# A change to a kernel

A Trainium2 kernel in Tile. Each change is traced through the code before it is run; then its result is given, and at the end why.

## The inputs

From the reference program:

~~~python
D_MODEL = 1024
BATCH = 1
SEQ = 1024
DEPTH = 2
N_MIXERS = 2
N_A = (DEPTH + N_MIXERS - 1) // N_MIXERS
N_B = DEPTH // N_MIXERS
RWKV_HEAD = 64
RWKV_HEADS = D_MODEL // RWKV_HEAD
D_DECAY_LORA = max(32, int(round(1.8 * D_MODEL ** 0.5 / 32)) * 32)
D_AAA_LORA = max(32, int(round(1.8 * D_MODEL ** 0.5 / 32)) * 32)
D_MV_LORA = max(32, int(round(1.3 * D_MODEL ** 0.5 / 32)) * 32)
D_GATE_LORA = max(32, int(round(0.6 * D_MODEL ** 0.8 / 32)) * 32)
GN_EPS = RWKV_HEAD * 1e-5
ATT_HEADS = 16
ATT_HEAD_DIM = D_MODEL // ATT_HEADS
KV_LATENT = 128
IDX_HEADS = 8
IDX_DIM = 64
TOPK_MAX = 256
TOPK_DIV = 4
Q_BLOCK = 128
DSA_PROJ = ATT_HEADS * ATT_HEAD_DIM + KV_LATENT + IDX_HEADS * IDX_DIM + IDX_DIM + IDX_HEADS
REL_BUCKETS = 32
REL_MAX_DIST = 128
FFN_HIDDEN = -(-8 * D_MODEL // (3 * 256)) * 256
DEEPNORM_ALPHA = (2 * DEPTH) ** 0.25
DEEPNORM_BETA = (8 * DEPTH) ** -0.25
LN_EPS = 1e-5
kernel_name = 'hybrid_rwkv7_dsa_deepnorm_adaln'
~~~

The reference program's inputs, by name, type and shape:

~~~text
x: float32 [1, 1024, 1024]
c: float32 [1, 1024]
ada_w: float32 [2, 1024, 6144]
ada_b: float32 [2, 6144]
ln_g: float32 [2, 2, 1024]
ln_b: float32 [2, 2, 1024]
ffn_w_in: float32 [2, 1024, 5632]
ffn_w_out: float32 [2, 2816, 1024]
rwkv_mu: float32 [1, 6, 1024]
rwkv_w_rkv: float32 [1, 3, 1024, 1024]
rwkv_w0: float32 [1, 1024]
rwkv_w1: float32 [1, 1024, 64]
rwkv_w2: float32 [1, 64, 1024]
rwkv_a0: float32 [1, 1024]
rwkv_a1: float32 [1, 1024, 64]
rwkv_a2: float32 [1, 64, 1024]
rwkv_v0: float32 [0, 1024]
rwkv_v1: float32 [0, 1024, 32]
rwkv_v2: float32 [0, 32, 1024]
rwkv_g1: float32 [1, 1024, 160]
rwkv_g2: float32 [1, 160, 1024]
rwkv_k_k: float32 [1, 1024]
rwkv_k_a: float32 [1, 1024]
rwkv_r_k: float32 [1, 16, 64]
rwkv_lnx_g: float32 [1, 1024]
rwkv_lnx_b: float32 [1, 1024]
rwkv_w_out: float32 [1, 1024, 1024]
dsa_w_in: float32 [1, 1024, 1736]
dsa_kv_norm: float32 [1, 128]
dsa_w_uk: float32 [1, 16, 64, 128]
dsa_w_uv: float32 [1, 16, 128, 64]
dsa_w_out: float32 [1, 1024, 1024]
rel_bias: float32 [32, 16]
~~~

## The kernel

This version passes the check below. Parts that the changes do not touch are left out, as marked.

~~~python
import math
from contextlib import ExitStack
import numpy as np
import concourse.bass as bass
import concourse.tile as tile
from concourse import mybir
from concourse._compat import with_exitstack
F32 = mybir.dt.float32
F32R = mybir.dt.float32r
BF16 = mybir.dt.bfloat16
I32 = mybir.dt.int32
I16 = mybir.dt.int16
AF = mybir.ActivationFunctionType
OP = mybir.AluOpType
AX = mybir.AxisListType
PSUM = bass.MemoryType.PSUM
P = 128
T = 1024
D = 1024
KT = D // P
HN = 512
NTT = HN // P
FH = 2816
FT = FH // P
KAPPA = math.exp(-0.5)
ALPHA = 4.0 ** 0.25
LN_EPS = 1e-5
GN_EPS = 64e-5
RMS_EPS = 1e-6
# ... lines 30 to 42 stand in the diff
            a[64 * e:64 * e + 64, C_SEL + ft * 32 + (ft // 4) * 2 + e] = 1.0
    s, t = p % 64, np.arange(64)
    for e in range(2):
        krow = (p // 64) != e
        a[:, C_M + e * 128:C_M + e * 128 + 64] = (s[:, None] < t[None, :]) & krow[:, None]
        a[:, C_M + e * 128 + 64:C_M + e * 128 + 128] = s[:, None] <= t[None, :]
    a[:, C_M64:C_M64 + 64] = s[:, None] > t[None, :]
    a[:, C_RST:C_RST + 64] = (t != 0)[None, :]
    a[:, C_CS:C_CS + P] = np.where(p[None, :] <= p[:, None], 0.0, LOWEST)
    a[:, C_CN:C_CN + P] = np.where(p[None, :] <= p[:, None], 0.0, NEG)
    a[0:P:32, C_E4] = 1.0
    oh = np.zeros((32, 384), np.float32)
    for i in range(384):
        n = 255 - i
        if 0 <= n <= 127:
# ... lines 58 to 62 left out
            oh[31, i] -= 1.0
    return a, oh
def dap(ap, off, dims):
    return bass.AP(tensor=ap.tensor, offset=ap.offset + off, ap=[list(d) for d in dims])
@with_exitstack
def trunk(ctx, tc, a, out):
    nc = tc.nc
    S = ctx.enter_context
    def pool(st, name, bufs=1, space=None):
        kw = {} if space is None else {"space": space}
        return st.enter_context(tc.tile_pool(name=name, bufs=bufs, reuse_waits="tile", **kw))
    cp = pool(ctx, "const")
    wp = pool(ctx, "w")
    cur = []
    def banks(st, name, **bufs):
        cur.append((pool(st, name, space=PSUM), bufs))
        st.callback(cur.pop)
    def psx(tag):
# ... lines 81 to 87 stand in the diff
    G = nc.gpsimd
    dma = nc.sync.dma_start
    def act(o, i, f=AF.Identity, **kw):
        return A.activation(o, i, f, **kw)
    def sub(eng, lo, x, hi):
        eng.tensor_tensor(lo, x, hi.bitcast(F32), op=OP.subtract)
    def hilo(hi, lo, x, eng=G):
        V.tensor_scalar(hi, x, 1.0, None, op0=OP.mult)
        sub(eng, lo, x, hi)
    def gmul(o, x, y):
        G.tensor_tensor(o, x, y, op=OP.mult)
# ... lines 99 to 105 stand in the diff
    modf = cp.tile([P, 2, 48], F32, name="modf")
    sa = ExitStack()
    banks(sa, "psA", t=2, u=1, g=2, l=3)
    with ExitStack() as st:
        p0 = pool(st, "p0")
        r1 = p0.tile([P, P], F32, name="r1")
        r2 = p0.tile([P, P], F32, name="r2")
        r3 = p0.tile([P, P], F32, name="r3")
        n = 0
        for nm in ("rwkv_mu", "rwkv_w0", "rwkv_a0", "rwkv_k_k", "rwkv_k_a", "rwkv_r_k", "rwkv_lnx_g", "rwkv_lnx_b"):
            k = 48 if nm == "rwkv_mu" else 8
            dma(r1[n:n + k, :], dap(a[nm], 0, [[P, k], [1, P]]))
            n += k
        dma(r2[0:32, :], dap(a["ln_g"], 0, [[P, 32], [1, P]]))
        dma(r2[32:64, :], dap(a["ln_b"], 0, [[P, 32], [1, P]]))
        dma(r2[64:112, :], dap(a["ada_b"], 0, [[P, 48], [1, P]]))
        dma(r3[0:48, :], dap(a["ada_b"], 6 * D, [[P, 48], [1, P]]))
# ... lines 123 to 126 left out
        pt = pst()
# ... lines 128 to 147 left out
    low = [V, V, G]
    def wst():
        return wp.tile([P, 1024], F32, tag="wst", bufs=3, name="wst")
    def split(st, n=1024, step=512):
        hi, lo = [], []
        for c in range(0, n, step):
            m = min(step, n - c)
            h_ = wp.tile([P, 512], F32R, tag="whi", bufs=6, name="whi")
            l_ = wp.tile([P, 512], F32R, tag="wlo", bufs=6, name="wlo")
# ... lines 157 to 159 left out
            hi.append(h_)
            lo.append(l_)
        return hi, lo
    def wcols(w, off, ld, ncol=P):
        st = wst()
        dma(st[:, :KT * ncol].rearrange("p (k n) -> p k n", n=ncol), dap(w, off, [[ld, P], [P * ld, KT], [1, ncol]]))
        kp = 512 // ncol
        hi, lo = split(st, KT * ncol, kp * ncol)
        v = lambda t: [t[k // kp][:, k % kp * ncol:k % kp * ncol + ncol] for k in range(KT)]
        return v(hi), v(lo)
    def wrows(w, k0, nk, col, ld):
        st = wst()
        dma(st[:, :nk * 512].rearrange("p (k n) -> p k n", n=512),
            dap(w, k0 * P * ld + col, [[ld, P], [P * ld, nk], [1, 512]]))
        hi, lo = split(st, nk * 512)
        return hi, lo
    def mm3(o, lh, ll, rh, rl, first, last):
# ... lines 177 to 187 stand in the diff
        for j in range(j0, j1):
            o = psx("l")
            for k2 in range(4):
                st = stage()
                dma(st.rearrange("p (k n) -> p k n", n=512),
                    dap(a["ada_w"], l * D * 6 * D + 2 * k2 * P * 6 * D + j * 512, [[6 * D, P], [P * 6 * D, 2], [1, 512]]))
                for i in range(2):
                    k = 2 * k2 + i
                    q = 32 * (k % 4)
                    mm(o[q:q + 32, :], csr[:, k, :], st[:, i * 512:i * 512 + 512], start=k < 4, stop=k >= 4,
                       skip_group_check=True)
                if k2 < 3:
                    yield
            pm = tmp()
            A.copy(pm, o)
            mp = pst()
            for i in range(4):
                mm(mp[:, i:i + 1], pm[:, i * P:(i + 1) * P], e4, start=i == 0, stop=True, skip_group_check=True)
            V.tensor_tensor(modf[:, l, j * 4:j * 4 + 4], mp[:, 0:4], adb[l][:, j * 4:j * 4 + 4], op=OP.add)
            yield
    def take(gen, n=1000):
# ... lines 209 to 214 stand in the diff
            st = stage()
            dma(st.rearrange("p (k n) -> p k n", n=512),
                dap(a["ada_w"], l * D * 6 * D + 2 * k2 * P * 6 * D + j * 512, [[6 * D, P], [P * 6 * D, 2], [1, 512]]))
            for i in range(2):
                k = 2 * k2 + i
                if k == 0:
                    V.tensor_scalar(acc, st[:, 0:512], csr[:, 0, 0:1], None, op0=OP.mult)
                else:
                    V.scalar_tensor_tensor(acc, st[:, i * 512:i * 512 + 512], csr[:, k, 0:1], acc, op0=OP.mult, op1=OP.add)
        mp = pst()
        for i in range(4):
            mm(mp[:, i:i + 1], acc[:, i * P:(i + 1) * P], ones, start=i == 0, stop=True, skip_group_check=True)
        V.tensor_tensor(modf[:, l, j * 4:j * 4 + 4], mp[:, 0:4], adb[l][:, j * 4:j * 4 + 4], op=OP.add)
    def ada_done(l, tmp):
        pt = pst()
        nc.tensor.transpose(pt[:48, :P], modf[:, l, :], ident)
# ... lines 231 to 233 left out
    hsc = cp.tile([P, 4, 8], F32, name="hsc")
    hbi = cp.tile([P, 4, 8], F32, name="hbi")
    def hin_vec(l, s):
# ... lines 237 to 242 left out
        else:
            pl, p_s = (i - 1) // 2, (i - 1) % 2
# ... lines 245 to 247 left out
    BW = 384
    bsd = tc.dram_tile([16, P * (BW + 1)], F32, name="bsd")
    def bias_table():
        st = wst()
# ... lines 252 to 258 left out
    with ExitStack() as st:
        ta = pool(st, "ada0")
        take(ada(0, 0, 4, lambda: ta.tile([P, D], F32, tag="ast", bufs=12, name="ast"),
# ... lines 262 to 294 left out
    def rwkv_head(hf, p1, res):
        h = [p1.tile([P, 513], F32, tag="h", bufs=8, name="h") for _ in range(KT)]
        for ft in range(KT):
# ... lines 298 to 301 left out
        for tt in range(NTT):
            xt = wst()
            dma(xt, a["x"][0, hf * HN + tt * P:hf * HN + tt * P + P, :])
            for q in range(2):
                pt = pst()
# ... lines 307 to 325 left out
        ga = lr().rearrange("p (k n) -> p k n", n=128)
# ... lines 327 to 330 left out
        for ft in range(KT):
# ... lines 332 to 342 left out
        for src, r0, n in ((pg, 0, 128), (pg2, 128, 32)):
# ... lines 344 to 351 left out
    def rwkv_proj(hf, p1, head, between):
# ... lines 353 to 355 left out
        def mix2(m):
            hi, lo = [], []
            for ft in range(KT):
                t = mix(m, ft)
                hi.append(p1.tile([P, HN], F32R, tag="xs", bufs=20, name="xs"))
# ... lines 361 to 391 left out
        xh, xl = mix2(1)
# ... lines 393 to 395 left out
        for ft in range(KT):
# ... lines 397 to 405 left out
        xh, xl = mix2(2)
# ... lines 407 to 416 left out
        for ft in range(KT):
# ... lines 418 to 430 left out
            at = tmp("sp", 4)
# ... lines 432 to 439 left out
            k2 = tmp("sp", 4)
# ... lines 441 to 443 left out
            for e in range(2):
                r0 = 64 * e
# ... lines 446 to 452 left out
        xh, xl = mix2(0)
        ss = psu()
        for ft in range(KT):
# ... lines 456 to 463 left out
            mm(ss[q:q + 32, :], cst[:, C_SEL + ft * 32:C_SEL + ft * 32 + 32], rk, start=ft < 4, stop=ft >= 4,
               skip_group_check=True)
# ... lines 466 to 480 left out
                t_ = tp.tile([P, 256], F32, tag="tt", bufs=1, name="tt")
# ... lines 482 to 500 left out
        for lh in (n1, t1):
# ... lines 502 to 514 left out
        for hf in range(2):
            dma(dap(tsd[hf], 32 * 64, [[4096, P], [64, 32], [1, 32]]), zz.rearrange("p (a b) -> p a b", b=32))
    with ExitStack() as st:
        tpA = pool(st, "tinvA")
        p1 = pool(st, "proj")
        heads = [[], []]
# ... lines 521 to 531 left out
        def between1(i):
            if i < 8:
                take(ti[0], 9)
                take(ad, 2)
            elif i == 8:
                take(ad)
                ada_done(0, tmp_)
                hin_vec(0, 1)
            elif i < 16:
                take(ti[1], 9)
                if i % 2 == 0:
                    tinv_merge(0, (i - 10) // 2, tpA)
            else:
                take(ti[1])
                tinv_merge(0, 3, tpA)
        take(hg[0])
        rwkv_proj(0, p1, heads[0], between0)
        take(hg[1])
# ... lines 550 to 556 stand in the diff
    def hint():
        return hp.tile([P, HN], F32R, tag="hin", bufs=16, name="hin")
    def ln_tiles(l, s, big):
        g = gbp.tile([P, D], F32, tag="G", name="G")
        dma(g, dap(modd[l], (24 * s + 16) * P, [[0, P], [1, D]]))
        if 2 * l + s == 0:
            return g, None, None
        i = 2 * l + s - 1
        lg, lb = big(), big()
        dma(lg, dap(a["ln_g"], i * D, [[0, P], [1, D]]))
        dma(lb, dap(a["ln_b"], i * D, [[0, P], [1, D]]))
        V.tensor_scalar(lg, lg, ALPHA, None, op0=OP.mult)
        V.tensor_scalar(lb, lb, ALPHA, None, op0=OP.mult)
        return g, lg, lb
    def resid(l, s, hf, tt, lnt, r=None):
        held = r is not None
        if not held:
            r = rz.tile([P, D], F32, tag="R", bufs=4, name="R")
        i = 2 * l + s
        if i == 0:
            dma(r, a["x"][0, hf * HN + tt * P:hf * HN + tt * P + P, :])
            V.tensor_scalar(r, r, ALPHA, None, op0=OP.mult)
        else:
            if not held:
                dma(r, zd[i - 1][hf][tt * P:tt * P + P, :])
            G.tensor_tensor(r, r, lnt[1], op=OP.mult)
            G.tensor_tensor(r, r, lnt[2], op=OP.add)
        return r
    def evac_y(r, o, n, lnt, tp):
        t = tp()
        V.scalar_tensor_tensor(t, lnt[0][:, n * 512:n * 512 + 512], 1.0, o, op0=OP.add, op1=OP.mult)
        V.tensor_tensor(r[:, n * 512:n * 512 + 512], r[:, n * 512:n * 512 + 512], t, op=OP.add)
    def layernorm(l, s, hf, tt, r, tp):
        st6 = tp.tile([P, 2, 6], F32, tag="st6", bufs=2, name="st6")
        for n in range(2):
            V.bn_stats(st6[:, n, :], r[:, n * 512:n * 512 + 512])
        mv = tp.tile([P, 4], F32, tag="mv", bufs=2, name="mv")
        V.bn_aggr(mv[:, 0:2], st6)
        V.tensor_scalar(mv[:, 1:2], mv[:, 1:2], LN_EPS, None, op0=OP.add)
        G.tensor_tensor(mv[:, 2:3], mv[:, 1:2], mhalf[:, 0:1], op=OP.pow)
        V.scalar_tensor_tensor(mv[:, 3:4], mv[:, 0:1], -1.0, mv[:, 2:3], op0=OP.mult, op1=OP.mult)
        act(r, r, scale=mv[:, 2:3], bias=mv[:, 3:4])
        i = 2 * l + s
        if i == 2:
            pass
        elif i < 3:
            dma(zd[i][hf][tt * P:tt * P + P, :], r)
        else:
            V.tensor_tensor(r, r, fin[0], op=OP.mult)
            V.tensor_tensor(r, r, fin[1], op=OP.add)
            dma(out[0, hf * HN + tt * P:hf * HN + tt * P + P, :], r)
    fin = []
    def out_proj(w, l, s, hf, xh, xl, tp, big, yt):
        lnt = ln_tiles(l, s, big)
        rr = [resid(l, s, hf, tt, lnt) for tt in range(NTT)]
        for n in range(2):
            o = quad()
            for k2 in range(KT // 2):
                wh, wl = wrows(w, 2 * k2, 2, n * 512, D)
                for tt in range(NTT):
                    for i in range(2):
                        k = 2 * k2 + i
                        mm3(o[tt], xh[k][:, tt * P:tt * P + P], xl[k][:, tt * P:tt * P + P], wh[i], wl[i],
                            k == 0, k == KT - 1)
            for tt in range(NTT):
                evac_y(rr[tt], o[tt], n, lnt, yt)
        for tt in range(NTT):
            layernorm(l, s, hf, tt, rr[tt], tp)
        return rr
    with ExitStack() as st:
# ... lines 627 to 636 left out
        s_cur = p2.tile([P, KT, 64], F32, tag="S", bufs=2, name="S")
# ... lines 638 to 649 left out
        def pre_chunk(hf, c):
# ... lines 651 to 672 left out
            for p in range(KT):
                for e in range(2):
                    r0 = 64 * (1 - e)
                    mm(o[r0:r0 + 64, p * 64:p * 64 + 64], cv[:, p, :], cst[:, C_CEN + 64 * e:C_CEN + 64 * e + 64],
                       start=True, stop=True)
            for e in range(2):
                r0 = 64 * (1 - e)
                A.copy(w_[r0:r0 + 64, e].rearrange("p a i -> p (a i)"), o[r0:r0 + 64, :])
            return g1, bk
        def chain_chunk(hf, c, s_cur, g1, bk, yq, ss):
            (cbk, cv, car), tt_, w_ = ct[c % 2], ttp[c % 2], uv[c % 2]
            z = psu()
            for p in range(KT):
                for e in range(2):
                    r0 = 64 * e
# ... lines 688 to 705 left out
                s_new = p2.tile([P, KT, 64], F32, tag="S", bufs=2, name="S")
# ... lines 707 to 721 left out
            mm(ss[32 * c4:32 * c4 + 32, :], cst[:, C_SEL:C_SEL + 32], sq.rearrange("p a t -> p (a t)"), start=True, stop=True,
               skip_group_check=True)
            return s_new
        def post_q(hf, q, yq, ss, oh, ol):
# ... lines 726 to 745 left out
            for ft in range(KT):
# ... lines 747 to 749 left out
                rb = p2.tile([P, 4, 64], F32, tag="rb", bufs=2, name="rb")
# ... lines 751 to 761 left out
                A.copy(oh[ft][:, t0:t0 + 256], r2)
                V.tensor_tensor(ol[ft][:, t0:t0 + 256], r2, oh[ft][:, t0:t0 + 256].bitcast(F32), op=OP.subtract)
        pend = []
        pre = pre_chunk(0, 0)
        for hf in range(2):
            oh = [hint() for _ in range(KT)]
            ol = [hint() for _ in range(KT)]
            for q in range(2):
                yq = p2.tile([P, KT, 256], F32, tag="yq", bufs=2, name="yq")
                ss = psu()
                for c in range(4 * q, 4 * q + 4):
                    s_cur = chain_chunk(hf, c, s_cur, *pre, yq, ss)
                    gc = hf * 8 + c + 1
                    if gc < 16:
                        pre = pre_chunk(gc // 8, gc % 8)
                    if 2 <= gc < 6:
                        tinv_merge(1, gc - 2, p2)
# ... lines 779 to 784 stand in the diff
    def hin_prep(i, hf, zt=None):
        if zt is None:
            zt = []
            for tt in range(NTT):
                zt.append(big())
                dma(zt[tt], zd[i - 1][hf][tt * P:tt * P + P, :])
        hi, lo = [], []
        for ft in range(KT):
            pt = pst()
            for tt in range(NTT):
                nc.tensor.transpose(pt[:, tt * P:tt * P + P], zt[tt][:, ft * P:ft * P + P], ident)
            t = bp.tile([P, HN], F32, tag="hf32", bufs=2, name="hf32")
            hi.append(hint())
            lo.append(hint())
            act(hi[ft], pt, scale=hsc[:, i, ft:ft + 1], bias=hbi[:, i, ft:ft + 1])
# ... lines 800 to 826 stand in the diff
                        if l == 0 and hf == 1 and j < 4 and j % 2 == 0:
                            ada_v(1, 10 + j // 2, big, yt)
                        if l == 0 and hf == 1 and j == 6:
                            ada_done(1, yt)
                            hin_vec(1, 0)
                            hin_vec(1, 1)
                    if g == 0:
                        lnt = ln_tiles(l, 1, big)
# ... lines 835 to 865 stand in the diff
        ckvh = ak.tile([P, 8, P], F32R, name="ckvh")
        ckvl = ak.tile([P, 8, P], F32R, name="ckvl")
        ckh = ak.tile([P, T], F32R, name="ckh")
        ckl = ak.tile([P, T], F32R, name="ckl")
        msk = {}
        for b in range(2, 8):
            msk[b] = ak.tile([P, (b + 1) * P], F32, name=f"sc{b}")
        msk[0] = cst[:, C_CN:C_CN + P]
        msk[1] = ak.tile([P, 256], F32, name="mk1")
        V.memset(msk[1][:, 0:128], 0.0)
        V.tensor_copy(msk[1][:, 128:256], cst[:, C_CN:C_CN + P])
        def dsa_proj(hf, tp, kih, kil, kvn, step):
            xh, xl = hin_prep(2, hf)
            dt = lambda: tp.tile([P, HN], F32, tag="dt", bufs=3, name="dt")
            sl_ = slice(hf * HN, hf * HN + HN)
            o = proj_fm(win, 1664, LDW, xh, xl, 72)
# ... lines 882 to 888 left out
            pt = pst()
# ... lines 890 to 892 left out
            V.tensor_copy(wix, pt[:, 0:32])
            qi = []
            for i in range(4):
                o = proj_fm(win, 1152 + i * P, LDW, xh, xl)
                h_ = tp.tile([P, HN], F32R, tag="qi", bufs=8, name="qi")
                l_ = tp.tile([P, HN], F32R, tag="qi", bufs=8, name="qi")
                A.copy(h_, o)
                V.tensor_tensor(l_, o, h_.bitcast(F32), op=OP.subtract)
                qi.append((h_, l_))
            for b in range(hf * 4, hf * 4 + 4):
                if b < 2:
                    continue
                n = (b + 1) * P
                tl = slice((b - hf * 4) * P, (b - hf * 4) * P + P)
                cut = [0, n] if n <= 512 else [0, n // 2, n]
                for h in range(8):
                    r0 = 64 * (h % 2)
# ... lines 910 to 916 stand in the diff
                        if h == 0:
                            e_ = min(s1, n - P)
                            V.tensor_scalar(msk[b][:, s0:e_], rl[:, :e_ - s0], wcol, None, op0=OP.mult)
                            if s1 == n:
                                V.scalar_tensor_tensor(msk[b][:, n - P:n], rl[:, n - P - s0:n - s0], wcol,
                                                       cst[:, C_CS:C_CS + P], op0=OP.mult, op1=OP.add)
                        else:
                            V.scalar_tensor_tensor(msk[b][:, s0:s1], rl[:, :s1 - s0], wcol, msk[b][:, s0:s1], op0=OP.mult, op1=OP.add)
            o = proj_fm(win, 1024, LDW, xh, xl)
            raw = dt()
            A.copy(raw, o)
            pt = pst()
            for tt in range(NTT):
                nc.tensor.transpose(pt[:, tt * P:tt * P + P], raw[:, tt * P:tt * P + P], ident)
            st_ = tp.tile([P, 12], F32, tag="rms", bufs=2, name="rms")
            jk = tp.tile([P, P], F32, tag="jk", bufs=2, name="jk")
            for tt in range(NTT):
# ... lines 934 to 943 left out
            pt = pst()
# ... lines 945 to 954 left out
        def topk(hf):
# ... lines 956 to 960 left out
            gate = yield
            k16 = []
            room = 0
            for b in bl:
# ... lines 965 to 970 left out
                i_ = big().bitcast(I32)[:, :w]
# ... lines 972 to 979 left out
            for bit in range(31, -1, -1):
# ... lines 981 to 998 left out
                gate = yield
            tofloat(key)
            for i, b in enumerate(bl):
                w = (b + 1) * P
                th = fl.bitcast(F32)[:, i:i + 1]
                V.tensor_scalar(jb[:, :w], msk[b], th, 0.0, op0=OP.is_gt, op1=OP.add, accum_out=ct_[:, i:i + 1])
                V.tensor_scalar(ct_[:, i:i + 1], ct_[:, i:i + 1], -1.0, float(TOPK), op0=OP.mult, op1=OP.add)
                eq = big()
                V.tensor_scalar(eq[:, :w], msk[b], th, None, op0=OP.is_equal)
                V.tensor_tensor_scan(eq[:, :w], eq[:, :w], eq[:, :w], 0.0, op0=OP.add, op1=OP.max)
                V.tensor_scalar(eq[:, :w], eq[:, :w], ct_[:, i:i + 1], None, op0=OP.is_le)
                V.scalar_tensor_tensor(eq[:, :w], msk[b], th, eq[:, :w], op0=OP.is_equal, op1=OP.mult)
                V.scalar_tensor_tensor(msk[b], msk[b], th, eq[:, :w], op0=OP.is_gt, op1=OP.add)
                V.tensor_scalar(msk[b], msk[b], -1.0, -NEG, op0=OP.add, op1=OP.mult)
            yield
        def hook(gen, per=1):
            next(gen)
            def step(gate):
                for _ in range(per):
                    try:
                        gen.send(gate)
# ... lines 1020 to 1138 stand in the diff
def kernel(**inputs):
    import concourse.bacc as _bacc
    import concourse.tile as _tile
    from concourse.bass_utils import run_bass_kernel_spmd as _run
    nc = _bacc.Bacc("TRN2", target_bir_lowering=False, num_devices=1)
    arrays, args = {}, {}
    for name in _INS:
        arrays[name] = np.ascontiguousarray(inputs[name])
    arrays["cst"], arrays["onehot"] = constants()
    named = {}
    for name, v in arrays.items():
        named[f"in_{name}_dram"] = v
        args[name] = nc.dram_tensor(f"in_{name}_dram", v.shape, mybir.dt.from_np(v.dtype), kind="ExternalInput").ap()
    out = nc.dram_tensor("out_0_dram", (1, T, D), F32, kind="ExternalOutput").ap()
# ... lines 1153 to 1156 left out
~~~

## The check

Each version is built for the chip and then run in the instruction-level simulator with its race detector on. The run must end, and the outputs must be finite and agree with the reference within bounds. A version can fail by a data race, a semaphore race, a deadlock, NaN or inf, wrong values, a read of memory that it has not written, or a refusal by the build. The simulator fills memory that was never written with NaN and refuses most reads of bytes that still belong to an earlier tile. Tile gives a tile its slot at its first write; tiles of one tag take their slots in the order in which the code first writes them, while other ready work may be reordered; a deadlock over slots is found when the kernel is built.

## Change 1, to the kernel above

~~~diff
--- before.py
+++ after.py
@@ -30,13 +30,12 @@
 NEG = -1.0e30
 LOWEST = -3.0e38
 TOPK = 256
-C_ID, C_J, C_CEN, C_SEL, C_M, C_M64, C_RST, C_CS, C_CN, C_E4 = 0, 128, 256, 384, 640, 896, 960, 1024, 1152, 1280
-C_ALL = 1281
+C_ID, C_CEN, C_SEL, C_M, C_M64, C_RST, C_CS, C_CN, C_E4 = 0, 128, 256, 512, 768, 832, 896, 1024, 1152
+C_ALL = 1153
 def constants():
     a = np.zeros((P, C_ALL), np.float32)
     p = np.arange(P)
     a[:, C_ID:C_ID + P] = np.eye(P)
-    a[:, C_J:C_J + P] = np.eye(P)[::-1]
     a[:, C_CEN:C_CEN + P] = np.eye(P) - (p[:, None] // 64 == p[None, :] // 64) / 64.0
     for ft in range(KT):
         for e in range(2):
@@ -81,7 +80,7 @@
         p, bufs = cur[-1]
         return p.tile([P, 512], F32, tag=tag, bufs=bufs[tag], name="ps" + tag)
     psg, pst, psu = (lambda: psx("g")), (lambda: psx("t")), (lambda: psx("u"))
-    quad = lambda: [psg(), psg(), psg(), psx("x")]
+    quad = lambda: [psg(), psg(), psg() if cur[-1][1]["g"] > 2 else psx("x"), psx("x")]
     mm = nc.tensor.matmul
     V = nc.vector
     A = nc.scalar
@@ -99,7 +98,6 @@
     cst = cp.tile([P, C_ALL], F32, name="cst")
     dma(cst, a["cst"])
     ident = cst[:, C_ID:C_ID + P]
-    jrev = cst[:, C_J:C_J + P]
     e4 = cst[:, C_E4:C_E4 + 1]
     NV1, NV2 = 104, 112
     vf = cp.tile([P, NV1 + NV2 + 48], F32, name="vf")
@@ -177,11 +175,12 @@
         mm(o, lh, rh, start=first, stop=False)
         mm(o, lh, rl, start=False, stop=False)
         mm(o, ll, rh, start=False, stop=last)
-    def proj_fm(w, off, ld, xhi, xlo, ncol=P):
+    bank = ["g"]
+    def proj_fm(w, off, ld, xhi, xlo, ncol=P, c=slice(0, 512)):
         wh, wl = wcols(w, off, ld, ncol)
-        o = psg()
+        o = psx(bank[0])
         for k in range(KT):
-            mm3(o[:ncol, :], wh[k], wl[k], xhi[k], xlo[k], k == 0, k == KT - 1)
+            mm3(o[:ncol, c], wh[k], wl[k], xhi[k][:, c], xlo[k][:, c], k == 0, k == KT - 1)
         return o
     modd = [tc.dram_tile([48, P], F32, name=f"modd{l}") for l in range(2)]
     def ada(l, j0, j1, stage, tmp):
@@ -209,6 +208,16 @@
         for _ in range(n):
             if next(gen, gen) is gen:
                 return
+    es = [slice(0, 64), slice(64, 128)]
+    def weave(ga, na, gb, nb):
+        ia = ib = 0
+        while ga or gb:
+            if ga and (not gb or ia * nb <= ib * na):
+                ia += 1
+                ga = None if next(ga, ga) is ga else ga
+            else:
+                ib += 1
+                gb = None if next(gb, gb) is gb else gb
     def ada_v(l, j, stage, tmp):
         acc = tmp()
         for k2 in range(4):
@@ -550,7 +559,8 @@
         rwkv_proj(1, p1, heads[1], between1)
     sa.close()
     low[:] = [V]
-    banks(ctx, "psB", t=2, u=2, g=3, x=1)
+    sb = ExitStack()
+    banks(sb, "psB", t=2, u=2, g=3, x=1)
     rz = pool(ctx, "rz")
     gbp = pool(ctx, "gb")
     hp = pool(ctx, "hin")
@@ -779,6 +789,9 @@
                 post_q(hf, q, yq, ss, oh, ol)
             out_proj(a["rwkv_w_out"], 0, 0, hf, oh, ol, p2, None,
                      lambda: p2.tile([P, 512], F32, tag="yt", bufs=2, name="yt"))
+    sb.close()
+    bank[0] = "u"
+    banks(ctx, "psC", t=2, u=2, g=2, x=2)
     bp = pool(ctx, "big")
     def big():
         return bp.tile([P, D], F32, tag="z4", bufs=8, name="z4")
@@ -800,27 +813,69 @@
             V.tensor_scalar(t, pt, hsc[:, i, ft:ft + 1], hbi[:, i, ft:ft + 1], op0=OP.mult, op1=OP.add)
             V.tensor_tensor(lo[ft], t, hi[ft].bitcast(F32), op=OP.subtract)
         return hi, lo
+    def hin_pair(i, q, zt, hi, lo):
+        for f0 in range(0, KT, 2):
+            pt = pst()
+            for f in range(2):
+                for j in range(2):
+                    nc.tensor.transpose(pt[:, (2 * f + j) * P:(2 * f + j + 1) * P], zt[2 * q + j][:, (f0 + f) * P:(f0 + f + 1) * P], ident)
+            for f in range(2):
+                ft, c, o = f0 + f, slice(q * 256, q * 256 + 256), pt[:, f * 256:f * 256 + 256]
+                t = bp.tile([P, HN], F32, tag="hf32", bufs=2, name="hf32")[:, 0:256]
+                act(hi[ft][:, c], o, scale=hsc[:, i, ft:ft + 1], bias=hbi[:, i, ft:ft + 1])
+                V.tensor_scalar(t, o, hsc[:, i, ft:ft + 1], hbi[:, i, ft:ft + 1], op0=OP.mult, op1=OP.add)
+                V.tensor_tensor(lo[ft][:, c], t, hi[ft][:, c].bitcast(F32), op=OP.subtract)
+    def out_pair(w, l, s, hf, q, xh, xl, lnt, rr, tp):
+        c = [slice(q * 256 + i * P, q * 256 + i * P + P) for i in range(2)]
+        for n in range(2):
+            o = [psx("x"), psx("x")]
+            for k2 in range(KT // 2):
+                wh, wl = wrows(w, 2 * k2, 2, n * 512, D)
+                for i in range(2):
+                    for j in range(2):
+                        k = 2 * k2 + j
+                        mm3(o[i], xh[k][:, c[i]], xl[k][:, c[i]], wh[j], wl[j], k == 0, k == KT - 1)
+                yield
+            for i in range(2):
+                evac_y(rr[2 * q + i], o[i], n, lnt, lambda: tp.tile([P, 512], F32, tag="yt", bufs=2, name="yt"))
+        for i in range(2):
+            layernorm(l, s, hf, 2 * q + i, rr[2 * q + i], tp)
+        yield
     FG = ((0, 8), (8, 15), (15, 22))
-    def ffn(l, hfs, zt=None, step=lambda gate: None):
+    NPAIR = 5
+    def ffn(l, hfs, zt=None, step=lambda gate: None, x=None):
         with ExitStack() as st:
             tp = pool(st, f"ffn{l}{hfs[0]}")
             yt = lambda: tp.tile([P, 512], F32, tag="yt", bufs=2, name="yt")
-            x = hin_prep(2 * l + 1, hfs[0], zt)
             win, wo = a["ffn_w_in"], a["ffn_w_out"]
             bi, bo_ = l * D * 2 * FH, l * FH * D
+            pairs = x is not None
+            if not pairs:
+                x = hin_prep(2 * l + 1, hfs[0], zt)
+            def gate_up(j, c, h_, l_):
+                og = proj_fm(win, bi + j * P, 2 * FH, *x, c=c)
+                sl = tp.tile([P, HN], F32, tag="sl", bufs=2, name="sl")
+                act(sl[:, c], og[:, c], AF.Silu)
+                ou = proj_fm(win, bi + FH + j * P, 2 * FH, *x, c=c)
+                V.tensor_tensor(sl[:, c], sl[:, c], ou[:, c], op=OP.mult)
+                hilo(h_[:, c], l_[:, c], sl[:, c], V if low[0] is G else G)
             for hf in hfs:
-                xh, xl = x
                 for g, (j0, j1) in enumerate(FG):
                     hh, hl = [], []
-                    for j in range(j0, j1):
-                        og = proj_fm(win, bi + j * P, 2 * FH, xh, xl)
-                        sl = tp.tile([P, HN], F32, tag="sl", bufs=2, name="sl")
-                        act(sl, og, AF.Silu)
-                        ou = proj_fm(win, bi + FH + j * P, 2 * FH, xh, xl)
-                        V.tensor_tensor(sl, sl, ou, op=OP.mult)
-                        hh.append(tp.tile([P, HN], F32R, tag="hid", bufs=16, name="hid"))
-                        hl.append(tp.tile([P, HN], F32R, tag="hid", bufs=16, name="hid"))
-                        hilo(hh[-1], hl[-1], sl, V if low[0] is G else G)
+                    hid = lambda: tp.tile([P, HN], F32R, tag="hid", bufs=16, name="hid")
+                    if g == 0 and pairs:
+                        for q in range(2):
+                            hin_pair(2 * l + 1, q, zt, *x)
+                            for j in range(NPAIR):
+                                if q == 0:
+                                    hh.append(hid())
+                                    hl.append(hid())
+                                gate_up(j, slice(q * 256, q * 256 + 256), hh[j], hl[j])
+                                step(hl[j])
+                    for j in range(j0 + len(hh), j1):
+                        hh.append(hid())
+                        hl.append(hid())
+                        gate_up(j, slice(0, HN), hh[-1], hl[-1])
                         step(hl[-1])
                         if l == 0 and hf == 0 and j < 20 and j % 2 == 0:
                             ada_v(1, j // 2, big, yt)
@@ -835,31 +890,36 @@
                         rr = [resid(l, 1, hf, tt, lnt, zt and zt[tt]) for tt in range(NTT)]
                     if g == 2 and hf != hfs[-1]:
                         x = hin_prep(2 * l + 1, hf + 1)
-                    for n in range(2):
-                        o = quad()
+                    for tt2, n in ([(None, 0), (None, 1)] if g < 2 or l == 0 else [(0, 0), (0, 1), (1, 0), (1, 1)]):
+                        tts = range(NTT) if tt2 is None else range(2 * tt2, 2 * tt2 + 2)
+                        o = quad() if tt2 is None else [psx("gx"[n]) for _ in range(2)]
                         for k2 in range(0, j1 - j0, 2):
                             nk = min(2, j1 - j0 - k2)
                             wh, wl = wrows(wo, j0 + k2, nk, bo_ + n * 512, D)
                             step(wl[0])
-                            for tt in range(NTT):
+                            for i_, tt in enumerate(tts):
                                 for i in range(nk):
                                     k = k2 + i
-                                    mm3(o[tt], hh[k][:, tt * P:tt * P + P], hl[k][:, tt * P:tt * P + P],
+                                    mm3(o[i_], hh[k][:, tt * P:tt * P + P], hl[k][:, tt * P:tt * P + P],
                                         wh[i], wl[i], k == 0, k == j1 - j0 - 1)
-                        for tt in range(NTT):
-                            evac_y(rr[tt], o[tt], n, lnt, yt)
-                if l == 1:
-                    fin.clear()
-                    for nm in ("ln_g", "ln_b"):
-                        fin.append(big())
-                        dma(fin[-1], dap(a[nm], 3 * D, [[0, P], [1, D]]))
-                for tt in range(NTT):
-                    layernorm(l, 1, hf, tt, rr[tt], tp)
+                        for i_, tt in enumerate(tts):
+                            evac_y(rr[tt], o[i_], n, lnt, yt)
+                        if tt2 is not None and n == 1:
+                            if l == 1 and tt2 == 0:
+                                fin.clear()
+                                for nm in ("ln_g", "ln_b"):
+                                    fin.append(big())
+                                    dma(fin[-1], dap(a[nm], 3 * D, [[0, P], [1, D]]))
+                            for tt in tts:
+                                layernorm(l, 1, hf, tt, rr[tt], tp)
+                if l == 0:
+                    for tt in range(NTT):
+                        layernorm(l, 1, hf, tt, rr[tt], tp)
     ffn(0, (0, 1))
     LDW = 1736
     win = a["dsa_w_in"]
     qd = [tc.dram_tile([KT, P, HN], F32, name=f"qd{h}") for h in range(2)]
-    rcd = [tc.dram_tile([KT, 8, P], F32, name=f"rcd{h}") for h in range(2)]
+    rcd = [tc.dram_tile([KT, 4, P], F32, name=f"rcd{h}") for h in range(4)]
     kw = ExitStack()
     with kw:
         ak = pool(kw, "attkeep")
@@ -910,7 +970,7 @@
                     qh, ql = (q[r0:r0 + 64, tl] for q in qi[h // 2])
                     wcol = wix[:, (b - hf * 4) * 8 + h:(b - hf * 4) * 8 + h + 1]
                     for s0, s1 in zip(cut, cut[1:]):
-                        o = psg()
+                        o = psx("gu"[h % 2])
                         mm3(o[:, :s1 - s0], qh, ql, kih[r0:r0 + 64, s0:s1], kil[r0:r0 + 64, s0:s1], True, True)
                         rl = tp.tile([P, 512], F32, tag="rl", bufs=3, name="rl")
                         act(rl[:, :s1 - s0], o[:, :s1 - s0], AF.Relu)
@@ -1020,119 +1080,149 @@
                     except StopIteration:
                         return
             return step
-        def attention(hf):
+        def attention(hf, q, tp, oh, ol):
+            b0 = 4 * hf + 2 * q
+            nb = b0 + 2
+            cq = slice(q * 256, q * 256 + 256)
+            def load_q(p):
+                q_ = tp.tile([P, 256], F32, tag="at", bufs=1, name="at")
+                dma(q_, qd[hf][p][:, cq])
+                qh = tp.tile([P, 256], F32R, tag="qh", bufs=1, name="qh")
+                ql = tp.tile([P, 256], F32R, tag="ql", bufs=1, name="ql")
+                hilo(qh, ql, q_)
+                uk = tp.tile([P, P], F32, tag="uk", bufs=1, name="uk")
+                dma(uk, dap(a["dsa_w_uk"], p * P * P, [[P, P], [1, P]]))
+                ukh = tp.tile([P, P], F32R, tag="ukh", bufs=1, name="ukh")
+                ukl = tp.tile([P, P], F32R, tag="ukl", bufs=1, name="ukl")
+                A.copy(ukh, uk)
+                V.tensor_tensor(ukl, uk, ukh.bitcast(F32), op=OP.subtract)
+                uvw = tp.tile([P, 2, 64], F32, tag="uvw", bufs=2, name="uvw")
+                dma(uvw, dap(a["dsa_w_uv"], 2 * p * P * 64, [[64, P], [P * 64, 2], [1, 64]]))
+                bias = tp.tile([P, 2, 256], F32, tag="bias", bufs=2, name="bias")
+                dma(bias, dap(bsd, 2 * p * P * (BW + 1) + 127, [[BW, P], [P * (BW + 1), 2], [1, 256]]))
+                sm = tp.tile([P, 8], F32, tag="sm", bufs=3, name="sm")
+                o = psg()
+                for e in range(2):
+                    mm3(o[:, e * 256:e * 256 + 256], ukh[es[e], :], ukl[es[e], :], qh[es[e], :], ql[es[e], :], True, True)
+                lh = tp.tile([P, HN], F32R, tag="lh", bufs=2, name="lh")
+                ll = tp.tile([P, HN], F32R, tag="ll", bufs=2, name="ll")
+                act(lh, o, scale=0.125)
+                V.scalar_tensor_tensor(ll, o, 0.125, lh.bitcast(F32), op0=OP.mult, op1=OP.subtract)
+                return lh, ll, uvw, bias, sm
+            def logits(e, lh, ll, uvw, bias, sm):
+                lgs = []
+                for bi in range(2):
+                    b = b0 + bi
+                    n = (b + 1) * P
+                    w = min(256, n)
+                    tl = slice(e * 256 + bi * P, e * 256 + bi * P + P)
+                    mb = tp.tile([P, 256], F32, tag="mb", bufs=3, name="mb")
+                    G.tensor_tensor(mb[:, 256 - w:], msk[b][:, n - w:n], bias[:, e, 256 - w:], op=OP.add)
+                    lg = big()
+                    mx = tp.tile([P, 4], F32, tag="mx", bufs=8, name="mx")
+                    cut = [0, n] if n <= 512 else [0, (n + 128) // 256 * 128, n]
+                    k = 0
+                    for s0, s1 in zip(cut, cut[1:]):
+                        o = psg()
+                        mm3(o[:, :s1 - s0], lh[:, tl], ll[:, tl], ckh[:, s0:s1], ckl[:, s0:s1], True, True)
+                        m = max(s0, min(s1, n - w))
+                        for u0, u1, in_ in ((s0, m, msk[b]), (m, s1, None)):
+                            if u1 == u0:
+                                continue
+                            m_ = mb[:, 256 - (n - u0):256 - (n - u1)] if in_ is None else msk[b][:, u0:u1]
+                            V.tensor_tensor_reduce(lg[:, u0:u1], o[:, u0 - s0:u1 - s0], m_, 1.0,
+                                                   mx[:, k - 1:k] if k else LOWEST, op0=OP.add, op1=OP.max,
+                                                   accum_out=mx[:, k:k + 1])
+                            k += 1
+                    V.tensor_scalar(mx[:, 3:4], mx[:, k - 1:k], -1.0, None, op0=OP.mult)
+                    act(lg[:, :n], lg[:, :n], AF.Exp, bias=mx[:, 3:4], accum_out=sm[:, bi * 2 + e:bi * 2 + e + 1])
+                    lgs.append(lg)
+                return lgs
+            def finish(p, rb, oT):
+                rbf = rb.rearrange("p a b -> p (a b)")
+                V.tensor_tensor(rbf, rbf, oT[:, 0:256], op=OP.mult)
+                hilo(oh[p][:, cq], ol[p][:, cq], rbf)
+            heads = [(p, e) for p in range(KT) for e in range(2)]
+            ld = load_q(0)
+            lg_n, end = logits(0, *ld), None
+            for p, e in heads:
+                lgs, (lh, ll, uvw, bias, sm) = lg_n, ld
+                if e == 0:
+                    lg_n = logits(1, *ld)
+                elif p < KT - 1:
+                    ld = load_q(p + 1)
+                    lg_n = logits(0, *ld)
+                if e == 0:
+                    ola = psu()
+                oe = ola[:, e * 256:e * 256 + 256]
+                for s in range(0, nb, 2):
+                    n = 512 if s < nb - 2 else 384
+                    pt = pst()
+                    for j in range(n // P):
+                        ks, bi = (s + j // 2, j % 2) if j < 2 or n == 512 else (s + 1, 1)
+                        nc.tensor.transpose(pt[:, j * P:j * P + P], lgs[bi][:, ks * P:ks * P + P], ident)
+                    ph = tp.tile([P, 512], F32R, tag="ph", bufs=2, name="ph")
+                    pl = tp.tile([P, 512], F32R, tag="pl", bufs=2, name="pl")
+                    A.copy(ph[:, :n], pt[:, :n])
+                    last = V.tensor_tensor(pl[:, :n], pt[:, :n], ph[:, :n].bitcast(F32), op=OP.subtract)
+                    for ks, u0, u1 in ((s, 0, 256), (s + 1, 256, n)):
+                        oo, kw_ = oe[:, 256 - (u1 - u0):], dict(skip_group_check=True)
+                        mm(oo, ckvh[:, ks, :], ph[:, u0:u1], start=ks == 0, stop=False, **kw_)
+                        mm(oo, ckvh[:, ks, :], pl[:, u0:u1], start=False, stop=False, **kw_)
+                        mm(oo, ckvl[:, ks, :], ph[:, u0:u1], start=False, stop=ks == nb - 1, **kw_)
+                if e == 0:
+                    if end:
+                        with tc.issue_after(last.ins):
+                            finish(*end)
+                    oT = psu()
+                ols = tp.tile([P, 256], F32, tag="ols", bufs=2, name="ols")
+                A.copy(ols, oe)
+                mm(oT[es[e], 0:256], uvw[:, e, :], ols, start=True, stop=True, skip_group_check=True)
+                if e == 1:
+                    V.reciprocal(sm[:, 4:8], sm[:, 0:4])
+                    pt = pst()
+                    nc.tensor.transpose(pt[:4, :P], sm[:, 4:8], ident)
+                    rc = tp.tile([4, P], F32, tag="rc", bufs=1, name="rc")
+                    V.tensor_copy(rc, pt[:4, :P])
+                    dma(rcd[2 * hf + q][p], rc)
+                    rb = tp.tile([P, 2, P], F32, tag="rb", name="rb")
+                    for e_ in range(2):
+                        dma(rb[es[e_]], dap(rcd[2 * hf + q], p * 4 * P + e_ * P, [[0, 64], [2 * P, 2], [1, P]]))
+                    end = p, rb, oT
+                yield
+            finish(*end)
+            yield
+        def mixer_dsa(hf):
             with ExitStack() as st:
                 tp = pool(st, f"att{hf}")
-                nb = [hf * 4 + bi + 1 for bi in range(4)]
-                at = lambda: tp.tile([P, HN], F32, tag="at", bufs=1, name="at")
-                oh, ol = [], []
-                for p in range(KT):
-                    q = at()
-                    dma(q, qd[hf][p])
-                    qh = tp.tile([P, HN], F32R, tag="qh", name="qh")
-                    ql = tp.tile([P, HN], F32R, tag="ql", name="ql")
-                    hilo(qh, ql, q)
-                    uk = tp.tile([P, P], F32, tag="uk", bufs=2, name="uk")
-                    dma(uk, dap(a["dsa_w_uk"], p * P * P, [[P, P], [1, P]]))
-                    ukh = tp.tile([P, P], F32R, tag="ukh", bufs=2, name="ukh")
-                    ukl = tp.tile([P, P], F32R, tag="ukl", bufs=2, name="ukl")
-                    A.copy(ukh, uk)
-                    V.tensor_tensor(ukl, uk, ukh.bitcast(F32), op=OP.subtract)
-                    uvw = tp.tile([P, 2, 64], F32, tag="uvw", bufs=2, name="uvw")
-                    dma(uvw, dap(a["dsa_w_uv"], 2 * p * P * 64, [[64, P], [P * 64, 2], [1, 64]]))
-                    bias = tp.tile([P, 2, 256], F32, tag="bias", bufs=2, name="bias")
-                    dma(bias, dap(bsd, 2 * p * P * (BW + 1) + 127, [[BW, P], [P * (BW + 1), 2], [1, 256]]))
-                    sm = tp.tile([P, 16], F32, tag="sm", bufs=2, name="sm")
-                    oT = psx("x")
-                    for e in range(2):
-                        r0 = 64 * e
-                        o = psg()
-                        mm3(o, ukh[r0:r0 + 64, :], ukl[r0:r0 + 64, :], qh[r0:r0 + 64, :], ql[r0:r0 + 64, :], True, True)
-                        lh = tp.tile([P, HN], F32R, tag="lh", bufs=2, name="lh")
-                        ll = tp.tile([P, HN], F32R, tag="ll", bufs=2, name="ll")
-                        act(lh, o, scale=0.125)
-                        V.scalar_tensor_tensor(ll, o, 0.125, lh.bitcast(F32), op0=OP.mult, op1=OP.subtract)
-                        lgs = []
-                        for bi in range(4):
-                            b = hf * 4 + bi
-                            n = (b + 1) * P
-                            w = min(256, n)
-                            tl = slice(bi * P, bi * P + P)
-                            mb = tp.tile([P, 256], F32, tag="mb", bufs=3, name="mb")
-                            G.tensor_tensor(mb[:, 256 - w:], msk[b][:, n - w:n], bias[:, e, 256 - w:], op=OP.add)
-                            lg = big()
-                            mx = tp.tile([P, 4], F32, tag="mx", bufs=8, name="mx")
-                            cut = [0, n] if n <= 512 else [0, (n + 128) // 256 * 128, n]
-                            k = 0
-                            for s0, s1 in zip(cut, cut[1:]):
-                                o = psg()
-                                mm3(o[:, :s1 - s0], lh[:, tl], ll[:, tl], ckh[:, s0:s1], ckl[:, s0:s1], True, True)
-                                m = max(s0, min(s1, n - w))
-                                for u0, u1, in_ in ((s0, m, msk[b]), (m, s1, None)):
-                                    if u1 == u0:
-                                        continue
-                                    m_ = mb[:, 256 - (n - u0):256 - (n - u1)] if in_ is None else msk[b][:, u0:u1]
-                                    V.tensor_tensor_reduce(lg[:, u0:u1], o[:, u0 - s0:u1 - s0], m_, 1.0,
-                                                           mx[:, k - 1:k] if k else LOWEST, op0=OP.add, op1=OP.max,
-                                                           accum_out=mx[:, k:k + 1])
-                                    k += 1
-                            V.tensor_scalar(mx[:, 3:4], mx[:, k - 1:k], -1.0, None, op0=OP.mult)
-                            act(lg[:, :n], lg[:, :n], AF.Exp, bias=mx[:, 3:4], accum_out=sm[:, bi * 2 + e:bi * 2 + e + 1])
-                            lgs.append(lg)
-                        ola = psu()
-                        for s in range(nb[3]):
-                            b0 = max(0, s - hf * 4)
-                            pt = pst()
-                            for bi in range(b0, 4):
-                                nc.tensor.transpose(pt[:, bi * P:bi * P + P], lgs[bi][:, s * P:s * P + P], ident)
-                            ph = tp.tile([P, 512], F32R, tag="ph", bufs=2, name="ph")
-                            pl = tp.tile([P, 512], F32R, tag="pl", bufs=2, name="pl")
-                            sl_ = slice(b0 * P, 512)
-                            A.copy(ph[:, sl_], pt[:, sl_])
-                            V.tensor_tensor(pl[:, sl_], pt[:, sl_], ph[:, sl_].bitcast(F32), op=OP.subtract)
-                            kw_ = dict(skip_group_check=True)
-                            mm(ola[:, sl_], ckvh[:, s, :], ph[:, sl_], start=s == 0, stop=False, **kw_)
-                            mm(ola[:, sl_], ckvh[:, s, :], pl[:, sl_], start=False, stop=False, **kw_)
-                            mm(ola[:, sl_], ckvl[:, s, :], ph[:, sl_], start=False, stop=s == nb[3] - 1, **kw_)
-                        ols = tp.tile([P, HN], F32, tag="ols", bufs=2, name="ols")
-                        A.copy(ols, ola)
-                        mm(oT[r0:r0 + 64, :], uvw[:, e, :], ols, start=True, stop=True, skip_group_check=True)
-                    V.reciprocal(sm[:, 8:16], sm[:, 0:8])
-                    pt = pst()
-                    nc.tensor.transpose(pt[:8, :P], sm[:, 8:16], ident)
-                    rc = tp.tile([8, P], F32, tag="rc", bufs=2, name="rc")
-                    V.tensor_copy(rc, pt[:8, :P])
-                    dma(rcd[hf][p], rc)
-                    rb = tp.tile([P, 4, P], F32, tag="rb", name="rb")
-                    for e in range(2):
-                        dma(rb[64 * e:64 * e + 64], dap(rcd[hf], p * 8 * P + e * P, [[0, 64], [2 * P, 4], [1, P]]))
-                    rbf = rb.rearrange("p a b -> p (a b)")
-                    V.tensor_tensor(rbf, rbf, oT, op=OP.mult)
-                    oh.append(hint())
-                    ol.append(hint())
-                    hilo(oh[p], ol[p], rbf)
-            with ExitStack() as st:
-                tp = pool(st, f"atto{hf}")
-                return out_proj(a["dsa_w_out"], 1, 0, hf, oh, ol, tp, big,
-                                lambda: tp.tile([P, 512], F32, tag="yt", bufs=2, name="yt"))
+                oh, ol = [hint() for _ in range(KT)], [hint() for _ in range(KT)]
+                take(attention(hf, 0, tp, oh, ol))
+                lnt = ln_tiles(1, 0, big)
+                rr = [resid(1, 0, hf, tt, lnt) for tt in range(NTT)]
+                out = [out_pair(a["dsa_w_out"], 1, 0, hf, q, oh, ol, lnt, rr, tp) for q in range(2)]
+                weave(attention(hf, 1, tp, oh, ol), 17, out[0], 10)
+                take(out[1])
+            return rr, (oh, ol)
         with ExitStack() as st:
             tp = pool(st, "dsaproj")
             kvn = tp.tile([P, P], F32, name="kvn")
             dma(kvn, dap(a["dsa_kv_norm"], 0, [[0, P], [1, P]]))
             kih = tp.tile([P, T], F32R, name="kih")
             kil = tp.tile([P, T], F32R, name="kil")
+            bank[0] = "x"
             tk = hook(topk(0), 2)
             dsa_proj(0, tp, kih, kil, kvn, tk)
             dsa_proj(1, tp, kih, kil, kvn, tk)
             for _ in range(17):
                 tk(msk[2])
-        zt = attention(0)
+        bank[0] = "u"
+        zt, x = mixer_dsa(0)
         tk = hook(topk(1))
         low[:] = [G]
-        ffn(1, (0,), zt, tk)
+        ffn(1, (0,), zt, tk, x)
         low[:] = [V]
-        zt = attention(1)
-    ffn(1, (1,), zt)
+        zt, x = mixer_dsa(1)
+    ffn(1, (1,), zt, x=x)
 _INS = ['x', 'c', 'ada_w', 'ada_b', 'ln_g', 'ln_b', 'ffn_w_in', 'ffn_w_out', 'rwkv_mu', 'rwkv_w_rkv', 'rwkv_w0', 'rwkv_w1',
         'rwkv_w2', 'rwkv_a0', 'rwkv_a1', 'rwkv_a2', 'rwkv_g1', 'rwkv_g2', 'rwkv_k_k', 'rwkv_k_a', 'rwkv_r_k', 'rwkv_lnx_g',
         'rwkv_lnx_b', 'rwkv_w_out', 'dsa_w_in', 'dsa_kv_norm', 'dsa_w_uk', 'dsa_w_uv', 'dsa_w_out', 'rel_bias']
~~~

### Trace

1. Hunks in order.
 - Constants: `C_J` goes, offsets shift, `C_ALL` 1153, `jrev` removed.
 - `quad` takes a second "x" when "g" has 2 buffers.
 - `proj_fm` takes its tag from `bank[0]` and a column slice `c`.
 - New `es`, `weave`.
 - psB (t2 u2 g3 x1) goes into `sb`, is closed after the RWKV block, and is followed by psC (t2 u2 g2 x2).
 - New `hin_pair` and `out_pair`. `ffn` gains a pair path for its input and, for l=1, for its last group.
 - `rcd` becomes four tiles of [8,4,128].
 - Index scores use `psx("gu"[h % 2])`.
 - `attention` works on 256 query columns as a generator. `mixer_dsa` weaves it with `out_pair`. `bank[0]` goes g, u, x, u.

2. Constants. Widths 128, 128, 256, 256, 64, 64, 128, 128, 1 give starts 0, 128, 256, 512, 768, 832, 896, 1024, 1152 and a total of 1153. No region overlaps. No printed line reads `jrev`; hidden lines cannot be judged.

3. PSUM pools. psB and psC each need 8 banks. `cur` holds only psB at `sb.close()`; the callback pops it and psC is pushed. The p2 block is already closed. `quad` gives g,g,g,x under psB and g,g,x,x under psC.

4. `proj_fm`. In psA the tag is "g", as before. In ffn it is "u": `og` and `ou` take both slots, and the next `og` waits for `act(sl[:, c], og[:, c], AF.Silu)`. In `dsa_proj` it is "x". For q=1 the matmuls write and the readers read columns 256:512 only. No unwritten column is read.

5. Does "u" deadlock in attention? Pair p writes `ola(p)`, then `oT(p)`. `ola(p)` ends at the e=1 `A.copy(ols, oe)`. `oT(p)` ends in `finish(p)`, traced before `oT = psu()` of p+1. `ola(p+1)` needs the slot of `ola(p)`, and `finish(p)` is queued behind the last `pl` subtraction of p+1's e=0, which needs only transposes. No cycle arises. `out_pair` uses "x" alone, which attention leaves free.

6. Other tags. `uvw` and `lh`/`ll` have two live generations, with bufs=2. `sm` has two with bufs=3. `rb` has one: `finish(p)` precedes the next `rb` write. "z4" holds four logits tiles plus `lg` and `lb`, six of eight. "hin" holds exactly sixteen, and `hin_pair` rewrites those same tiles after `out_pair` has read them, a WAR that the tile history records. The att pool shrinks, since `at`, `qh`, `ql`, `ols` and `rb` halve and the added `yt` is 4 KiB.

7. Causal loop. For b0=0, nb=2: s=0, n=384, blocks (0,0),(0,1),(1,1). The second matmul group uses u0=256, u1=384, so `oe[:, 128:]`. For b0=2, nb=4: s=0 has n=512 with blocks (0,0),(0,1),(1,0),(1,1); s=2 has 384. For b0=6, nb=8: the last s=6 reads block 7 from bi=1 only, whose logits are 8 blocks wide. All indices fit.

8. Accumulation in `ola`: e=1's `start=ks == 0` clears the bits of the whole bank. e=0's group has already ended in queue order, and its data stay. Both use K=128 operands (`ckvh[:, ks, :]`), so there is one row tile. `oT` uses K=128 too, with outputs on separate partition halves.

9. Reciprocals: `sm` column bi*2+e becomes row bi*2+e of `rc`; the read starts at p*512 + e_*128 with step 256. This agrees, and `finish` multiplies by `oT[:, 0:256]`.

10. `load_q`. The new lines are `o = psg()` and, for both e, `mm3(o[:, e * 256:e * 256 + 256], ukh[es[e], :], ukl[es[e], :], qh[es[e], :], ql[es[e], :], True, True)`.
 At e=0 the operands lie on partitions 0..63, so K=64 at row position 0. At e=1 they lie on 64..127, row position 64. M is 128 in both, so both write all four quadrants. The column halves 0:256 and 256:512 share one 2 KiB bank. The removed code called `o = psg()` inside the e loop, giving each row half a live tile of its own.
 Does anything hold the e=1 matmuls until e=0's have finished writing? All operands come from full-height `hilo` and copy results, so e=1 is ready when e=0 is. The readers of `o`, `act(lh, o, scale=0.125)` and the `V.scalar_tensor_tensor` into `ll`, come after both. Only the TensorE queue order separates them.
 The Trainium skill's PSUM page says that different row tiles may not access one bank at the same time, that software must synchronise them, and that 4 or more fp32 columns raise the collision. Its TensorE page says that matmuls on distinct row groups run concurrently with starts about 4 ns apart. Completion in program order does not separate the overlapping writes. Tile's tracking gives two TensorE instructions in one bank queue order only, and that does not cover two row tiles. No line closes this.

11. Is the index-score change the same case? h even takes a "g" bank and h odd a "u" bank, so row positions 0 and 64 never share a live bank. That place is sound, and it shows by contrast what `load_q` lacks.

12. `ffn` for l=1. Steps: 27 for `gate_up`, 16 in groups 0 and 1, then 8 before `fin`: 51, above the 33 or so sends that `topk(1)` needs. The `hid` tag holds 16 tiles in group 0. Group 2 uses two "g" banks for n=0 and two "x" for n=1. The residual overwrites `zt` only after both `hin_pair` calls have read it. For l=0, `layernorm` still follows both n, and `gate_up` sees the new `x` only in the next hf.

13. `weave`: attention yields 16 times plus one, `out[0]` 8 times plus one; both run out. `out` in `mixer_dsa` is local, so `layernorm` still names the output tensor.

14. Weighing. Indices, slots and values close on the printed lines. What stays open is step 10: every `load_q` puts two row tiles into one bank and the same quadrants with no wait between them. It first occurs at p=0 of the first attention pass. The arithmetic would otherwise be right, so the likely first failure is a PSUM bank conflict. The doubt is whether the detector models concurrency within TensorE; if not, the version likely passes.

Verdict before the run: it fails with a data race (chance of passing: 45 in 100).

### Result

The version failed with a data race.

~~~text
PsumBankConflict: PSUM bank conflict (core 0): PE WRITE(psg_17660) and the earlier PE WRITE(psg_17660) both use PSUM bank 4, partitions 0-31, and nothing orders them: the earlier instruction is PE instruction #9170 and engine PE is only synchronized with PE instructions through #9167. PSUM collision: two Tensor Engine matmuls from different row tiles (stationary operands at SBUF partitions 0 and 64, tiling mode 64x128) write the same PSUM bank quadrant (partitions 0-127 and 0-127) without ordering. The PE array runs different row tiles of one tiling mode concurrently; on trn2 this is NRT error 1004 (PSUM_COLLISION) at 4 or more fp32 columns per matmul and silently wrong sums at 1-2 columns.
Prior Instruction I-17663 :  PE Matmult wait:S[DVE_49]>=2279 out=[dt.float32@psg_17660_set:[[512, 128], [1, 256]]] in=[dt.float32r@qh_17645_set:[[256, 64], [1, 256]], dt.float32r@ukl_17652_set:[[128, 64], [1, 128]]] start_tensor_calc=False stop_tensor_calc=True tile_size=(64, 128) tile_position=(0, 0) 
Current Instruction I-17664 :  PE Matmult out=[dt.float32@psg_17660_set+256:[[512, 128], [1, 256]]] in=[dt.float32r@qh_17645_set+16384:[[256, 64], [1, 256]], dt.float32r@ukh_17651_set+8192:[[128, 64], [1, 128]]] start_tensor_calc=True stop_tensor_calc=False tile_size=(64, 128) tile_position=(64, 0) 
~~~

## Trying a fix

Step 10 found it. I-17663 is the e=0 `ukl` matmul at tile_position (0, 0), I-17664 the first e=1 matmul at (64, 0); both write psg_17660, bank 4, the latter from column 256. A repair must give each row tile its own live bank.

~~~diff
--- before.py
+++ after.py
@@ -1102,11 +1102,12 @@
                 dma(bias, dap(bsd, 2 * p * P * (BW + 1) + 127, [[BW, P], [P * (BW + 1), 2], [1, 256]]))
                 sm = tp.tile([P, 8], F32, tag="sm", bufs=3, name="sm")
-                o = psg()
-                for e in range(2):
-                    mm3(o[:, e * 256:e * 256 + 256], ukh[es[e], :], ukl[es[e], :], qh[es[e], :], ql[es[e], :], True, True)
                 lh = tp.tile([P, HN], F32R, tag="lh", bufs=2, name="lh")
                 ll = tp.tile([P, HN], F32R, tag="ll", bufs=2, name="ll")
-                act(lh, o, scale=0.125)
-                V.scalar_tensor_tensor(ll, o, 0.125, lh.bitcast(F32), op0=OP.mult, op1=OP.subtract)
+                for e in range(2):
+                    o = psg()
+                    c = slice(e * 256, e * 256 + 256)
+                    mm3(o[:, 0:256], ukh[es[e], :], ukl[es[e], :], qh[es[e], :], ql[es[e], :], True, True)
+                    act(lh[:, c], o[:, 0:256], scale=0.125)
+                    V.scalar_tensor_tensor(ll[:, c], o[:, 0:256], 0.125, lh[:, c].bitcast(F32), op0=OP.mult, op1=OP.subtract)
                 return lh, ll, uvw, bias, sm
             def logits(e, lh, ll, uvw, bias, sm):
~~~

Each row tile now writes its own "g" tile, and a reused slot waits for the two readers of its old tile. Both "g" buffers can be live, but each tile's readers follow at once, so no slot cycle arises. SBUF space is unchanged, and `lh` and `ll` are still filled over all 512 columns. The remaining risk is a second fault, since the run stopped early in attention and the woven passes and paired ffn have not yet been exercised. Chance of passing: 82 in 100.

The patched version passed the check.

The run confirms that separate "g" tiles end the reported conflict and that the rest of the changed kernel passes in the simulator; the patched version was not run on a chip. The patch cures the fault and keeps the 256-column passes and the weave. It gives up the single 512-column evacuation: `act` and `V.scalar_tensor_tensor` now run once per half. Above, "A repair must give each row tile its own live bank" is too strong: a wait that puts the e=1 matmuls after the e=0 matmuls have completed would also do.

## Why change 1 failed

The rule that decides the case is on the Trainium skill's PSUM page: matmuls from different row tiles of one tiling mode may not write one bank and quadrant at the same time, and software has to order them. Disjoint column halves do not help, because the rule goes by bank and quadrant. Before the change each head half had a whole tile to itself. A chip would be harmed, since each matmul here writes 256 columns, far above the width at which that page measures the error.

The trace in hindsight. The verdict before the run was right, and step 10 decided it. The result settles the doubt of step 14: the checker does model concurrent row tiles within the Tensor Engine. Step 11 rightly cleared the index scores, whose halves use different tags; the patched version leaves those lines as they are and passes.

One reason in step 5 is too short. The last `pl` subtraction needs more than transposes: `pl` has two buffers, so with more than two rounds of s it also waits for earlier matmuls into `ola(p+1)`. Those need only the slot that `ola(p)` has left, so the step's conclusion of no cycle stands.

Step 6 counts one generation too many for `lh` and `ll`: `logits(1, *ld)` of a pair, their last reader, is traced before `load_q(p + 1)` writes the next ones, so one generation is live at a time. The two buffers are enough either way.

The counts recount as given: 27 + 16 + 8 = 51 steps, 17 and 9 yields, and a constant total of 1153. Step 12's figure for the sends that `topk` needs leans on a loop partly left out.

To carry over. When a change packs matmuls from operands at different SBUF start partitions (here 0 and 64) into one PSUM tile, check that something other than Tensor Engine queue order separates them. Disjoint columns of the same bank and quadrant do not.
